# A change to a kernel

A Trainium2 kernel in raw Bass. Each change is traced through the code before it is run; then its result is given, and at the end why.

## The inputs

From the reference program:

~~~python
D_MODEL = 2048
BATCH = 1
SEQ = 256
DEPTH = 1
GRID_W = 64
CTX_LEN = 256
MIX_WIDTH = D_MODEL
DA_HEADS = 8
DA_QK_DIM = 64
DA_V_DIM = 2 * DA_QK_DIM
DA_WIDTH = DA_HEADS * DA_V_DIM
NA_HEADS = 8
NA_HEAD_DIM = 128
NA_WIDTH = NA_HEADS * NA_HEAD_DIM
NA_WIN_ROWS = 8
NA_WIN_COLS = 16
Q_BLOCK = 128
ROPE_BASE = 10000.0
NORM_EPS = 1e-6
SUBLN_EPS = 1e-5
IN_COLS = 4 * DA_WIDTH + 4 * NA_WIDTH
NA_OFF = 4 * DA_WIDTH
CHUNK = 64
D_MIX = D_MODEL
D_CONV = D_MIX // 2
D_MLSTM = D_MIX - D_CONV
CONV_K = 3
M_HEADS = 8
M_HEAD_DIM = D_MLSTM // M_HEADS
D_IN = 3 * D_CONV + 4 * D_MLSTM + 2 * M_HEADS
PEER_HEADS = 8
N_KEYS = 128
N_EXPERTS = N_KEYS * N_KEYS
PEER_TOPK = 16
PEER_QDIM = 256
PEER_HALF = PEER_QDIM // 2
PEER_BLOCK = 128
ALPHA = (2 * DEPTH) ** 0.25
BETA = (8 * DEPTH) ** -0.25
LN_EPS = 1e-5
_drawn_inputs = setup_inputs
def setup_inputs(seed=0):
    out = dict(first_inputs(seed))
    for name, value in second_inputs(seed + 1).items():
        if name != "x":
            out[name + "_2"] = value
    return out
def setup_inputs(seed=0):
    import zlib
    import numpy as np
    out = dict(_drawn_inputs(seed))
    spreads = {}
    factors = {'norm_g': 8.0,
     'b_mod': 3.572,
     'lam_q1': 8.0,
     'lam_k1': 8.0,
     'lam_q2': 3.851,
     'lam_k2': 8.0,
     'subln_g': 8.0,
     'rpb': 8.0,
     'ln_in_b_2': 4.67,
     'conv_b_2': 8.0,
     'mh_norm_g_2': 5.159,
     'ln1_b_2': 5.065,
     'ln2_b_2': 5.616}
    for name, (base, spread) in spreads.items():
        noise = np.random.default_rng([zlib.crc32(name.encode()), seed]).standard_normal(out[name].shape)
        drawn = base * np.exp(spread * noise) if base else spread * noise
        out[name] = __import__('jax').numpy.asarray(drawn.astype(out[name].dtype))
    for name, factor in factors.items():
        out[name] = (out[name] * factor).astype(out[name].dtype)
    return out
~~~

## The kernel

This version passes the check below. Parts that the changes do not touch are left out, as marked.

~~~python
import concourse.bass as bass
from concourse import mybir
from contextlib import ExitStack, contextmanager
T = 256
D = 2048
P = 128
KT = D // P
TT = T // P
WA = 1024
HEADS = 8
SLAB = 1024
LAMBDA_INIT = 0.2
MASKED = -1e30
ALPHA = 2 ** 0.25
N_KEYS = 128
# ... lines 16 to 26 left out
def peer_block_kernel(nc, io):
    F, R = mybir.dt.float32, mybir.dt.float32r
# ... lines 29 to 32 left out
    ds = bass.ds
# ... lines 34 to 37 left out
    def sem(name):
        used.append(nc.alloc_semaphore(name=name))
        return used[-1]
# ... lines 41 to 51 left out
    with ctx:
# ... lines 53 to 125 left out
        def chain(eng, name):
            if name not in chains:
                chains[name] = [sem(name), 0]
# ... lines 129 to 141 left out
        v_view = io["v"].rearrange("(i j) (a c) -> (j a) i c", j=N_KEYS, a=2)
# ... lines 143 to 185 left out
        with ExitStack() as first:
            def buf(name, shape, dt=F, where=first):
                return where.enter_context(nc.sbuf_tensor(name, shape, dt))
# ... lines 189 to 200 left out
            with ExitStack() as ph:
# ... lines 202 to 212 left out
                x_in = [sem(f"x_in{i}") for i in range(4)]
                c_in = sem("c_in")
                exp_c, silu_c, sq, rms_asked, rms_given, normed = (
                    sem(n) for n in ("exp_c", "silu_c", "sq", "rms_asked", "rms_given", "normed"))
                tr, tr_out, mod_out, lam_asked, lam_given, affine, x_round = (
                    sem(n) for n in ("tr", "tr_out", "mod_out", "lam_asked", "lam_given", "affine", "x_round"))
                with stage() as blk:
# ... lines 220 to 301 left out
                    def _(pe):
                        pe.sem_inc(multiplied, 2)
                        pe.wait_ge(silu_c, 1)
                        def mod_tiles(first_tile, last_tile):
                            with loop(pe, last_tile - first_tile, 2) as j:
                                for u in range(2):
                                    for half in range(2):
                                        s = 2 * u + half
                                        pe.wait_ge(raw_ready[s], j * 8 + (8 * first_tile + 16))
                                        for k in range(8):
                                            kk = 8 * half + k
                                            last = pe.matmul(PS[:, 7, ds(j * 2 + 2 * (first_tile + u), 2)],
# ... lines 314 to 327 left out
            def project(half_name, q_sb, k_sb, v_sb, g_sb, rope, nxt, ph, more_loads):
# ... lines 329 to 331 left out
                acc_free, copied, permuted, perm_free = (sem(f"{x}_{n}") for x in ("acc_free", "copied", "permuted", "perm_free"))
                staged = buf(f"staged_{n}", [P, 2, T], F, ph)
                roped = buf(f"roped_{n}", [P, 2, 2, T], F, ph)
                with stage() as blk:
# ... lines 336 to 370 left out
                    def _(dve):
# ... lines 372 to 374 left out
                        rotated = sem(f"rotated_{n}")
# ... lines 376 to 414 left out
            def attend_a(q_sb, k_sb, v_sb, ph):
# ... lines 416 to 423 left out
                head_in, s_used, scores, mx, nm, exps, recips, recl, p1s, attn, attnT, attnT_sb, pv, o_out = (
                    sem("a_" + x) for x in names)
                with stage() as blk:
# ... lines 427 to 436 left out
                    def _(pe):
                        with loop(pe, HEADS, 2) as h:
# ... lines 439 to 449 left out
                            def values(e):
# ... lines 451 to 458 left out
                                for c in range(4):
                                    last = pe.matmul(PS[:, 6 + t, 0:P], atT[:, t, c * P:(c + 1) * P],
                                                     v_sb[:, c, ds(h * P + w * P, P)], start=(c == 0), stop=(c == 3))
# ... lines 462 to 501 left out
                    def _(act):
                        act.preload_act_table(ACT.Exp)
                        with loop(act, HEADS, 2) as h:
# ... lines 505 to 514 left out
                            def copy_o(e):
                                w, t = e // 2, e % 2
                                act.wait_ge(pv, h * 2 + (e + 1))
                                act.activation(o_a[:, t, ds(h * P + w * P, P)], PS[:, 6 + t, 0:P], ACT.Copy).then_inc(o_out, 1)
# ... lines 519 to 530 left out
            def attend_b(q_sb, k_sb, v_sb, bias, ph):
# ... lines 532 to 538 left out
                head_in, s_used, scores, biased, mx, exps, recips, attnT, attnT_sb, pv, o_out, masked = (
                    sem("b_" + x) for x in names)
                scale = float(P) ** -0.5
                with stage() as blk:
                    @blk.gpsimd
                    def _(pool):
                        clear_last_stage(pool)
                        pool.sem_inc(s_used, 4)
                        m = na_mask[:, None, :].broadcast_to([P, 4, 64])
# ... lines 548 to 557 left out
                    def _(pe):
                        with loop(pe, HEADS, 2) as h:
# ... lines 560 to 567 left out
                            def values(e):
# ... lines 569 to 576 left out
                                for c in range(4):
                                    last = pe.matmul(PS[:, 6 + t, 0:P], atT[:, t, c * P:(c + 1) * P],
                                                     v_sb[:, c, ds(h * P + w * P, P)], start=(c == 0), stop=(c == 3))
# ... lines 580 to 616 left out
                    def _(act):
                        act.preload_act_table(ACT.Exp)
                        with loop(act, HEADS, 2) as h:
# ... lines 620 to 628 left out
                            def copy_o(e):
# ... lines 630 to 632 left out
                                act.activation(o_b[:, t, ds(h * P + w * P, P)], PS[:, 6 + t, 0:P], ACT.Copy,
# ... lines 634 to 646 left out
            def gate(g_sb, o_sb, norm, ph, n):
                ex = buf(f"ex_{n}", [P, TT, WA], F, ph)
                one, two, ssq, asked, given = (sem(f"{x}_{n}") for x in ("g_exp", "g_silu", "g_ssq", "g_asked", "g_given"))
                if norm:
                    ss = buf("ss", [P, 3, TT * HEADS], F, ph)
                    sub_g = buf("sub_g", [P, P], F, ph)
                    loaded = sem("sub_g_in")
                with stage() as blk:
# ... lines 655 to 666 left out
                    def _(dve):
# ... lines 668 to 677 left out
                        if norm:
# ... lines 679 to 682 left out
                            step(dve.tensor_tensor(o3, o3, ss[:, 0, :, None].broadcast_to([P, TT * HEADS, P]), ALU.mult))
                            step(dve.scalar_tensor_tensor(o3, o3, 1.0 - LAMBDA_INIT,
                                                          sub_g[:, None, :].broadcast_to([P, TT * HEADS, P]), ALU.mult, ALU.mult))
                        dve.tensor_tensor(o_sb[:, :, :], o_sb[:, :, :], ex[:, :, :], ALU.mult)
            for n in ("a", "b"):
                with ExitStack() as ph:
# ... lines 689 to 693 left out
                    if n == "b":
                        bias = buf("bias", [P, TT, HEADS, T], F, ph)
                        bias_in = sem("bias_in")
# ... lines 697 to 716 left out
            with ExitStack() as ph:
# ... lines 718 to 724 left out
                tr, rnd, cp, diag_made, gate_mm, gate_out, xin, gated, resid, squared, asked, given, prod = (
                    sem(x + "_1") for x in ("tr", "rnd", "cp", "diag_made", "gate_mm", "gate_out", "xin", "gated", "resid",
                                            "squared", "asked", "given", "prod"))
                m0 = split_at["out"]
                with stage() as blk:
# ... lines 730 to 786 left out
                    def _(dve):
# ... lines 788 to 801 left out
                        with loop(dve, 4, 2) as c:
                            for u in range(2):
# ... lines 804 to 806 left out
                                for t in range(TT):
                                    i = dve.tensor_tensor(tmp[:, t, :], PS[:, 4 + 2 * u + t, :],
                                                          gate_b[:, ds(c * 512 + u * 512, 512)], ALU.mult)
                                i.then_inc(gated, 1)
                                dve.wait_ge(gated, c + (u + 3))
                                for t in range(TT):
                                    hh = h_buf[:, t, ds(c * 512 + u * 512, 512)]
# ... lines 814 to 829 left out
        def buf2(name, shape, dt=F, where=second):
            return where.enter_context(nc.sbuf_tensor(name, shape, dt))
# ... lines 832 to 839 left out
        with ExitStack() as ph:
# ... lines 841 to 850 left out
            tr, rnd, cp, par_in, wg_round, wg_split, gates_done, zeroed, c_copied, conv, conv_free, acc_free, vo_free = (
                sem(x + "_2") for x in ("tr", "rnd", "cp", "par_in", "wg_round", "wg_split", "gates_done", "zeroed", "c_copied",
                                        "conv", "conv_free", "acc_free", "vo_free"))
            m0 = split_at["in2"]
            with stage() as blk:
# ... lines 856 to 932 left out
                def _(dve):
# ... lines 934 to 939 left out
                    with loop(dve, HEADS, 2) as j:
                        for u in range(2):
# ... lines 942 to 946 left out
                            def tap(n):
                                return cv[:, n, ds(j + u, 1)]
# ... lines 949 to 972 left out
        with ExitStack() as ph:
# ... lines 974 to 988 left out
            (g_abs, g_exp, g_ln, g_dve, g_tr, g_rows, g_b, g_em, g_trb, g_col, par_in, head_in, s_used, scores, tri, exps, wts, nums,
             num_sb, dens, hms, o_exp, asked, given, ymr, tr, rnd, cp, neg_made) = (
                sem(x + "_3") for x in ("g_abs", "g_exp", "g_ln", "g_dve", "g_tr", "g_rows", "g_b", "g_em", "g_trb", "g_col",
# ... lines 992 to 994 left out
            with stage() as blk:
# ... lines 996 to 1007 left out
                def _(act):
# ... lines 1009 to 1021 left out
                    with loop(act, HEADS, 2) as h:
                        for w in range(2):
                            act.wait_ge(tri, h + (w + 1))
                            a0, a1 = colb[:, 0, 0, ds(h + w, 1)], colb[:, 1, 0, ds(h + w, 1)]
# ... lines 1026 to 1081 left out
                def _(dve):
# ... lines 1083 to 1104 left out
                    with loop(dve, HEADS, 2) as h:
# ... lines 1106 to 1113 left out
                        for w in range(2):
# ... lines 1115 to 1118 left out
                            dve.tensor_tensor(den[:, w, 1, :], den[:, w, 0, :], colb[:, :, 1, ds(h + w, 1)].rearrange("p t o -> p (t o)"),
# ... lines 1120 to 1139 left out
                    step(dve.tensor_tensor(ex[:, :, :], ex[:, :, :], mh_g[:, None, :].broadcast_to([P, TT, WA]), ALU.mult))
# ... lines 1141 to 1154 left out
        with ExitStack() as ph:
            par = [buf2(f"parb{i}", [P, D], F, ph) for i in range(2)]
            par_in, acc_free, resid, asked, given, stored, ready = (
                sem(x + "_4") for x in ("par_in", "acc_free", "resid", "asked", "given", "stored", "ready"))
            m0 = split_at["out2"]
            with stage() as blk:
# ... lines 1161 to 1188 left out
                def _(dve):
                    step = chain(dve, "dve_out2")
                    dve.sem_inc(acc_free, 2)
                    with loop(dve, 4, 2) as c:
                        for u in range(2):
# ... lines 1194 to 1196 left out
                            for t in range(TT):
                                hh = h_buf[:, t, ds(c * 512 + u * 512, 512)]
# ... lines 1199 to 1209 left out
        def buf3(name, shape, dt=F, where=top):
            return where.enter_context(nc.sbuf_tensor(name, shape, dt))
        pick = buf3("pick", [P, 3, T])
        hT = top.enter_context(ExitStack())
        h_hi_at = nc.sbuf_base
        h_hi = buf3("h2_hi", [P, KT, T], R, hT)
        h_lo = buf3("h2_lo", [P, KT, T], R, hT)
        with ExitStack() as ph:
            qp = buf3("qp", [P, 2 * HEADS, T], F, ph)
            keys = buf3("keys", [P, 2 * HEADS, N_KEYS], F, ph)
            sv = buf3("sv", [P, TT, 2 * HEADS, TOPK], F, ph)
            si = buf3("si", [P, TT, 2 * HEADS, TOPK], F, ph)
            ts = buf3("ts", [P, TT, HEADS, TOPK], F, ph)
            gt = buf3("gt", [P, TT, HEADS, TOPK], F, ph)
            gs = buf3("gs", [P, TT, HEADS, 2], F, ph)
            eid = buf3("eid", [P, TT, 2, HEADS, TOPK], F, ph)
            t8 = buf3("t8", [P, TT, TOPK], F, ph)
            i8 = buf3("i8", [P, TT, TOPK], U32, ph)
            rest = buf3("rest", [P, TT, 256], F, ph)
            cand = buf3("cand", [P, TT, 256], F, ph)
            abu = buf3("abu", [P, TT, 2, TOPK], U32, ph)
            abf = buf3("abf", [P, TT, 2, TOPK], F, ph)
            eq = buf3("eq", [P, TT, 2, 256], F, ph)
            tr, rnd, cp, keys_in, acc_free, s_done, s_free, tk, sh, g_exp, g_ready, p_tr, p_out = (
                sem(x + "_5") for x in ("tr", "rnd", "cp", "keys_in", "acc_free", "s_done", "s_free", "tk", "sh", "g_exp",
                                        "g_ready", "p_tr", "p_out"))
            m0 = split_at["wq"]
            with stage() as blk:
                @blk.sync
                def _(sp):
                    sp.dma_start(keys[:, :, :], io["keys"]).then_inc(keys_in, 16)
                    load_slabs(sp, src_wq, base["wq"], NRAW, N_WQ)
                    load_slabs(sp, src_u, base["u"], 0, NRAW)
                @blk.gpsimd
                def _(pool):
                    clear_last_stage(pool)
                @blk.tensor
                def _(pe):
                    transpose_in(pe, h_buf, None, cp, tr, banks=(0, 1))
                    pe.wait_ge(cp, 8)
                    with loop(pe, 2 * HEADS, 2) as j:
                        for u in range(2):
                            pe.wait_ge(acc_free, j + (u + 1))
                            for half in range(2):
                                feature_slab(pe, PS[:, 2 + u, 0:T], j * 2, m0 + 2 * u + half, half, h_hi, h_lo, slice(0, T))
                    pe.wait_ge(acc_free, 2 + 2 * HEADS)
                    pe.wait_ge(keys_in, 16)
                    for hp in range(2 * HEADS):
                        pe.wait_ge(s_free, hp + 1)
                        for t in range(TT):
                            last = pe.matmul(PS[:, 4 + hp % 2, t * N_KEYS:(t + 1) * N_KEYS], qp[:, hp, t * P:(t + 1) * P],
                                             keys[:, hp, :], start=True, stop=True)
                        last.then_inc(s_done, 1)
                    pe.wait_ge(g_ready, 1)
                    for a in range(3):
                        for t in range(TT):
                            src = gt[:, t, :, :] if a == 2 else eid[:, t, a, :, :]
                            last = pe.transpose(PS[:, a, t * P:(t + 1) * P], src.rearrange("p h k -> p (h k)"), ident)
                    last.then_inc(p_tr, 1)
                @blk.scalar
                def _(act):
                    transposed_round(act, tr, h_hi, rnd, banks=(0, 1))
                    act.sem_inc(acc_free, 2)
                    with loop(act, 2 * HEADS, 2) as j:
                        for u in range(2):
                            for s in range(2):
                                round_slab(act, j * 2, m0 + 2 * u + s + 1)
                            act.wait_ge(multiplied, j * 2 + (2 + m0 + 2 * u + 2))
                            act.activation(qp[:, j + u, :], PS[:, 2 + u, 0:T], ACT.Copy).then_inc(acc_free, 1)
                    act.wait_ge(sh, 1)
                    act.activation(gt[:, :, :, :], gt[:, :, :, :], ACT.Exp).then_inc(g_exp, 1)
                    act.wait_ge(p_tr, 1)
                    act.activation(pick[:, :, :], PS[:, 0:3, 0:T], ACT.Copy).then_inc(p_out, 1)
                @blk.vector
                def _(dve):
                    step = chain(dve, "dve_top")
                    transposed_split(dve, h_hi, h_lo, rnd, cp, banks=(0, 1))
                    with loop(dve, N_WQ, NRAW) as i:
                        for s in range(NRAW):
                            split_slab(dve, i, m0 + s + 1)
                    dve.sem_inc(s_free, 2)
                    low = -3.0e38
                    def top16(src, n, values_of, count, first):
# ... lines 1293 to 1298 stand in the diff
                        for t in range(TT):
                            dve.max_index(i8[:, t, 0:8], t8[:, t, 0:8], src[t])
                            i = dve.match_replace(rest[:, t, 0:n], t8[:, t, 0:8], src[t], low)
                        after(i, first + 2)
                        for t in range(TT):
                            i = dve.max(t8[:, t, 8:16], rest[:, t, 0:n])
                        after(i, first + 3)
                        for t in range(TT):
                            i = dve.max_index(i8[:, t, 8:16], t8[:, t, 8:16], rest[:, t, 0:n])
                        after(i, first + 4)
# ... lines 1309 to 1314 stand in the diff
                            dve.tensor_copy(sv[:, :, j + u, :], t8[:, :, :])
                            dve.tensor_copy(si[:, :, j + u, :], i8[:, :, :]).then_inc(tk, 1)
                            dve.wait_ge(tk, j * 5 + (5 * u + 5))
                    b0 = 5 * 2 * HEADS
                    per = 9
                    iota16 = cst[:, C_IOTA:C_IOTA + TOPK]
                    with loop(dve, HEADS) as h:
                        def after(i, k):
                            i.then_inc(tk, 1)
                            dve.wait_ge(tk, h * per + (b0 + k))
                        for t in range(TT):
                            s0 = sv[:, t, h * 2, :][:, :, None].broadcast_to([P, TOPK, TOPK])
                            s1 = sv[:, t, h * 2 + 1, :][:, None, :].broadcast_to([P, TOPK, TOPK])
                            i = dve.tensor_tensor(cand[:, t, :].rearrange("p (a b) -> p a b", a=TOPK), s0, s1, ALU.add)
                        after(i, 1)
                        top16([cand[:, t, :] for t in range(TT)], 256, None, lambda k: h * per + (b0 + k), 1)
                        dve.tensor_copy(ts[:, :, h, :], t8[:, :, :])
                        dve.tensor_scalar(abu[:, :, 0, :], i8[:, :, :], 4, None, ALU.logical_shift_right)
                        after(dve.tensor_scalar(abu[:, :, 1, :], i8[:, :, :], 15, None, ALU.bitwise_and), 6)
                        after(dve.tensor_copy(abf[:, :, :, :], abu[:, :, :, :]), 7)
                        for t in range(TT):
                            for half in range(2):
                                e3 = eq[:, t, half, :].rearrange("p (k a) -> p k a", k=TOPK)
                                i = dve.tensor_tensor(e3, abf[:, t, half, :][:, :, None].broadcast_to([P, TOPK, TOPK]),
                                                      iota16[:, None, :].broadcast_to([P, TOPK, TOPK]), ALU.is_equal)
                        after(i, 8)
                        for t in range(TT):
                            for half in range(2):
                                e3 = eq[:, t, half, :].rearrange("p (k a) -> p k a", k=TOPK)
                                i = dve.tensor_tensor(e3, e3, si[:, t, h * 2 + half, :][:, None, :].broadcast_to([P, TOPK, TOPK]),
                                                      ALU.mult)
                        after(i, 9)
                        for t in range(TT):
                            for half in range(2):
                                e3 = eq[:, t, half, :].rearrange("p (k a) -> p k a", k=TOPK)
                                dve.tensor_reduce(eid[:, t, half, h, :], e3, X, ALU.add)
                    for t in range(TT):
                        i = dve.tensor_tensor(gt[:, t, :, :], ts[:, t, :, :], ts[:, t, :, 0:1].broadcast_to([P, HEADS, TOPK]),
                                              ALU.subtract)
                    i.then_inc(sh, 1)
                    dve.wait_ge(g_exp, 1)
                    step(dve.tensor_reduce(gs[:, :, :, 0], gt[:, :, :, :], X, ALU.add))
                    step(dve.reciprocal(gs[:, :, :, 1], gs[:, :, :, 0]))
                    for t in range(TT):
                        i = dve.tensor_tensor(gt[:, t, :, :], gt[:, t, :, :], gs[:, t, :, 1:2].broadcast_to([P, HEADS, TOPK]),
                                              ALU.mult)
                    i.then_inc(g_ready, 1)
        wt = buf3("wt", [P, N_KEYS, T])
        acc_free = sem("acc_free_u")
        m0 = split_at["u"]
        with stage() as blk:
            @blk.sync
            def _(sp):
                load_slabs(sp, src_u, base["u"], NRAW, N_U)
                load_slabs(sp, src_v, base["v"], 0, NRAW)
            @blk.gpsimd
            def _(pool):
                clear_last_stage(pool)
            @blk.tensor
            def _(pe):
                with loop(pe, N_KEYS, 2) as j:
                    for u in range(2):
                        pe.wait_ge(acc_free, j + (u + 1))
                        for half in range(2):
                            feature_slab(pe, PS[:, u, 0:T], j * 2, m0 + 2 * u + half, half, h_hi, h_lo, slice(0, T))
            @blk.scalar
            def _(act):
                act.preload_act_table(ACT.Gelu)
                act.sem_inc(acc_free, 2)
                with loop(act, N_KEYS, 2) as j:
                    for u in range(2):
                        for s in range(2):
                            round_slab(act, j * 2, m0 + 2 * u + s + 1)
                        act.wait_ge(multiplied, j * 2 + (2 + m0 + 2 * u + 2))
                        act.activation(wt[:, j + u, :], PS[:, u, 0:T], ACT.Gelu).then_inc(acc_free, 1)
            @blk.vector
            def _(dve):
                with loop(dve, N_U, NRAW) as i:
                    for s in range(NRAW):
                        split_slab(dve, i, m0 + s + 1)
        GT = 4
# ... lines 1396 to 1402 stand in the diff
                def _(pool):
                    clear_last_stage(pool)
                    pool.sem_inc(weighed, 2)
# ... lines 1406 to 1414 stand in the diff
                    with loop(dve, T // GT, 2) as g:
                        for u in range(2):
                            for t in range(GT):
                                tok = ds(g * GT + (u * GT + t), 1)
                                i = dve.tensor_scalar(row_hot[:, u, t, :], iota, pick[:, 0, tok], pick[:, 2, tok],
                                                      ALU.is_equal, ALU.mult)
                            i.then_inc(rows_made, 1)
                        for u in range(2):
                            dve.wait_ge(dense, g + (u + 1))
                            w = wt[:, :, ds(g * GT + u * GT, GT)]
                            dve.tensor_tensor(w, w, PS[:, 2 + u, :].rearrange("p (t j) -> p j t", t=GT), ALU.mult).then_inc(weighed, 1)
                @blk.tensor
                def _(pe):
                    with loop(pe, T // GT, 2) as g:
                        for u in range(2):
                            pe.wait_ge(rows_made, g + (u + 1))
                            pe.wait_ge(cols_made, g + (u + 1))
                            for t in range(GT):
                                last = pe.matmul(PS[:, 2 + u, t * N_KEYS:(t + 1) * N_KEYS], row_hot[:, u, t, :],
                                                 col_hot[:, u, t, :], start=True, stop=True)
                            last.then_inc(dense, 1)
        with ExitStack() as ph:
            wj_hi = [buf3(f"wj_hi{i}", [P, T], R, ph) for i in range(2)]
            wj_lo = [buf3(f"wj_lo{i}", [P, T], R, ph) for i in range(2)]
            hb = nc.alloc_sbuf_tensor_at("hb", [P, TT, D], F, offset=h_hi_at)
            par = [nc.alloc_sbuf_tensor_at(f"parc{i}", [P, D], F, offset=h_hi_at + (TT + i) * D * 4) for i in range(2)]
            wj_round, wj_split, late_in, ff_done, asked, given, ready, out_done = (
                sem(x + "_6") for x in ("wj_round", "wj_split", "late_in", "ff_done", "asked", "given", "ready", "out_done"))
            m0 = split_at["v"]
            with stage() as blk:
                @blk.sync
                def _(sp):
                    load_slabs(sp, src_v, base["v"], NRAW, N_V)
                    for t in range(TT):
                        sp.wait_ge(ready, t + 1)
                        sp.dma_start(io["out"][t * P:(t + 1) * P, :], hb[:, t, :]).then_inc(out_done, 16)
                    sp.wait_ge(out_done, 32)
                @blk.gpsimd
                def _(pool):
                    clear_last_stage(pool)
                    pool.dma_start(hb[:, :, :], h_dram).then_inc(late_in, 16)
                    for i, name in enumerate(("ln2_g", "ln2_b")):
                        pool.dma_start(par[i][:, :], bcast(io[name])).then_inc(late_in, 16)
                def split_weights(act, dve, j, u):
                    n = u if j is None else j + u
                    if act is not None:
                        act.wait_ge(multiplied, 2 + m0 - 4 + 2 * u + 2 if j is None else j * 2 + (2 + m0 - 4 + 2 * u + 2))
                        act.activation(wj_hi[u % 2][:, :], wt[:, n, :], ACT.Copy).then_inc(wj_round, 1)
                    if dve is not None:
                        dve.wait_ge(wj_round, n + 1)
                        dve.tensor_tensor(wj_lo[u % 2][:, :], wt[:, n, :], wj_hi[u % 2][:, :].bitcast(F), ALU.subtract)\
                           .then_inc(wj_split, 1)
                @blk.scalar
                def _(act):
                    def pair(j, last):
                        for u in range(2):
                            split_weights(act, None, j, u)
                            for s in range(2):
                                if not (last and u == 1 and s == 1):
                                    round_slab(act, None if j is None else j * 2, m0 + 2 * u + s + 1)
                    with loop(act, N_KEYS - 2, 2) as j:
                        pair(j, False)
                    for u in range(2):
                        split_weights(act, None, None, N_KEYS - 2 + u)
                        for s in range(2 - u):
                            round_slab(act, None, m0 + 2 * (N_KEYS - 2 + u) + s + 1)
                    for t in range(TT):
                        act.wait_ge(asked, t + 1)
                        act.activation(mv[:, t, 3:4], mv[:, t, 2:3], ACT.Sqrt).then_inc(given, 1)
                @blk.vector
                def _(dve):
                    step = chain(dve, "dve_last")
                    with loop(dve, N_KEYS - 2, 2) as j:
                        for u in range(2):
                            split_weights(None, dve, j, u)
                            for s in range(2):
                                split_slab(dve, j * 2, m0 + 2 * u + s + 1)
                    for u in range(2):
                        split_weights(None, dve, None, N_KEYS - 2 + u)
                        for s in range(2 - u):
                            split_slab(dve, None, m0 + 2 * (N_KEYS - 2 + u) + s + 1)
# ... lines 1496 to 1506 left out
                def _(pe):
                    def expert_slab(j, m, n, a, first, last_one):
# ... lines 1509 to 1511 left out
                        for t in range(TT):
                            tok = slice(t * P, (t + 1) * P)
                            for c in range(2):
                                col = slice(c * 512, (c + 1) * 512)
                                last = mm3(pe, PS[:, 4 * t + 2 * a + c, :], (wj_hi[n % 2][:, tok], wj_lo[n % 2][:, tok]),
                                           (w_hi[m % 2][:, col], w_lo[m % 2][:, col]), first, last_one)
# ... lines 1518 to 1521 left out
                    with loop(pe, N_KEYS - 4, 2) as j:
# ... lines 1523 to 1525 left out
                    for n in range(N_KEYS - 2, N_KEYS):
                        for a in range(2):
                            expert_slab(None, m0 + 2 * n + a, n, a, False, n == N_KEYS - 1)
# ... lines 1529 to 1532 left out
def constants():
# ... lines 1534 to 1549 left out
    j, col = (p % 64)[:, None], np.arange(64)[None, :]
    c0 = np.clip(j - 8, 0, 48)
    c[:, C_NAMASK:C_NAMASK + 64] = np.where((col >= c0) & (col < c0 + 16), 0.0, MASKED)
# ... lines 1553 to 1564 left out
def lay_out(i):
# ... lines 1566 to 1571 left out
    return {
# ... lines 1573 to 1587 left out
        "keys": i["peer_keys_2"][0].reshape(2 * HEADS, N_KEYS, P).transpose(2, 0, 1),
        "w_out2_s": token_slabs(i["w_out_2"][0]), "wq_s": feature_slabs(i["peer_wq_2"][0]),
        "u_s": np.ascontiguousarray(i["peer_u_2"][0].reshape(N_KEYS, N_KEYS, 2, 8, P).transpose(1, 2, 4, 3, 0)).reshape(2 * N_KEYS, P, SLAB),
# ... lines 1591 to 1607 left out
~~~

## The check

Each version is built for the chip and then run in the instruction-level simulator with its race detector on. The run must end, and the outputs must be finite and agree with the reference within bounds. A version can fail by a data race, a semaphore race, a deadlock, NaN or inf, wrong values, a read of memory that it has not written, or a refusal by the build. The simulator fills memory that was never written with NaN and refuses most reads of bytes that still belong to an earlier tile.

## Change 1, to the kernel above

~~~diff
--- before.py
+++ after.py
@@ -1293,6 +1293,7 @@
                         def after(i, k):
                             i.then_inc(tk, 1)
                             dve.wait_ge(tk, count(k))
+                            dve.wait_ge(tk, 1)
                         for t in range(TT):
                             i = dve.max(t8[:, t, 0:8], src[t])
                         after(i, first + 1)
@@ -1309,6 +1310,7 @@
                     with loop(dve, 2 * HEADS, 2) as j:
                         for u in range(2):
                             dve.wait_ge(s_done, j + (u + 1))
+                            dve.wait_ge(s_done, 1)
                             top16([PS[:, 4 + u, t * N_KEYS:(t + 1) * N_KEYS] for t in range(TT)], N_KEYS, None,
                                   lambda k: j * 5 + k, 5 * u)
                             dve.sem_inc(s_free, 1)
@@ -1396,7 +1398,9 @@
         with ExitStack() as ph:
             row_hot = buf3("row_hot", [P, 2, GT, N_KEYS], F, ph)
             col_hot = buf3("col_hot", [P, 2, GT, N_KEYS], F, ph)
-            rows_made, cols_made, dense, weighed = (sem(x) for x in ("rows_made", "cols_made", "dense", "weighed"))
+            col_of = buf3("col_of", [P, 2, GT], F, ph)
+            rows_made, cols_made, dense, weighed, col_in = (
+                sem(x) for x in ("rows_made", "cols_made", "dense", "weighed", "col_in"))
             iota = cst[:, C_IOTA:C_IOTA + N_KEYS]
             with stage() as blk:
                 @blk.gpsimd
@@ -1406,9 +1410,10 @@
                     with loop(pool, T // GT, 2) as g:
                         for u in range(2):
                             pool.wait_ge(weighed, g + (u + 1))
+                            pool.tensor_copy(col_of[:, u, :], pick[:, 1, ds(g * GT + u * GT, GT)]).then_inc(col_in, 1)
+                            pool.wait_ge(col_in, g + (u + 1))
                             for t in range(GT):
-                                i = pool.tensor_scalar(col_hot[:, u, t, :], iota, pick[:, 1, ds(g * GT + (u * GT + t), 1)], None,
-                                                       ALU.is_equal)
+                                i = pool.tensor_scalar(col_hot[:, u, t, :], iota, col_of[:, u, t:t + 1], None, ALU.is_equal)
                             i.then_inc(cols_made, 1)
                 @blk.vector
                 def _(dve):
~~~

### Trace

1. Hunks in order.
 - Hunk 1: in `after` inside `top16`, adds `dve.wait_ge(tk, 1)` behind `dve.wait_ge(tk, count(k))`.
 - Hunk 2: adds `dve.wait_ge(s_done, 1)` behind `dve.wait_ge(s_done, j + (u + 1))`, ahead of reads of PSUM banks 4 and 5.
 - Hunk 3: adds SBUF buffer `col_of` [P, 2, 4] F in `ph` and semaphore `col_in`.
 - Hunk 4: on pool, adds a copy from `pick[:, 1, ...]` to `col_of[:, u, :]` that raises `col_in`, then a wait. The scalar of the `col_hot` instruction now comes from `col_of[:, u, t:t+1]`.

2. Hunk 1: can the new wait block? In the first loop `count` is `j * 5 + k` with `first = 5 * u`. At j=0, u=0 the first `after` asks 0+1 = 1; the copied `si` later raises 5. At j=8, u=1 the first value is 40+6 = 46. At j=14, u=1 the targets are 76 to 79, then 80. In the head loop the first `top16` target is 80+2 = 82 and the last is at h=7: 63+80+5 = 148. Every target is at least 1, and the printed increments only raise `tk`, so the preceding wait already implies the new one. It weakens nothing, because the stronger wait stays.

3. Hunk 2: `s_done` rises once per `hp` on PE. The existing wait asks 1 at j=0, u=0; 10 at j=8, u=1; 16 at j=14, u=1. The new wait asks 1 after each of these. `sem_inc(s_free, 1)` still follows `top16`, whose last `after` has completed the reads of the PSUM slice. Closed by `dve.wait_ge(s_done, j + (u + 1))`.

4. Hunk 3, space and life. `col_of` takes 2 * 4 * 4 = 32 bytes per partition, in the same stack as `row_hot` and `col_hot`, 4096 bytes each. The full total needs left-out allocations, and growth is small. It leaves with `ph`, so `wj_hi` and `wj_lo` start where they did before; `hb` and `parc` use the fixed `h_hi_at`. `col_in` comes from `sem(...)`, which appends it to `used` like its four neighbours. The bodies of `stage` and `clear_last_stage` are left out, so how `used` is recycled is not shown.

5. Hunk 4, index: does `col_of` hold the right tokens? At g=0, u=0 the source is columns 0 to 3; g=0, u=1 gives 4 to 7. At g=30, u=1 it is 124 to 127, and at g=62, u=1 it is 252 to 255, inside T=256. The old scalar index was `g * GT + (u * GT + t)`, which equals the start plus t. `col_of[:, u, t:t+1]` picks element t, shape [P, 1]. Source and destination are both [P, 4] float32, so the values are bit-for-bit the old ones, barring special patterns irrelevant to column indices.

6. Legality: all of `col_of`, `pick`, `iota` and `col_hot` are in SBUF. The Trainium skill's GPSIMD reference lists `tensor_copy` as a common operation and bars only PSUM. The scalar remains a float32 per-partition operand.

7. Read after write on pool: can the first `tensor_scalar` see stale or unwritten `col_of`? The copy carries `.then_inc(col_in, 1)` and the next line is `pool.wait_ge(col_in, g + (u + 1))`. Trip values: group 0 raises to 1 and asks 1; group 31 raises to 32 and asks 32; group 63 raises to 64 and asks 64. Only pool raises it, once per group, so no other increment can meet the wait and no cycle forms. By the GPSIMD page, a write's completion means that the data has landed. Both halves are written before their own first read.

8. Write after read: does group n's copy overwrite `col_of[u]` while group n-2 still reads it? `weighed` starts at 2 and group n asks n+1, so DVE has weighed groups 0 to n-2. At n=2 the wait for 3 needs group 0 weighed; that needs `dense` ≥ 1, and PE waits `cols_made` ≥ 1, raised by group 0's last `tensor_scalar`. At n=63 the wait asks 64, needing group 61. Earlier scalars t=0..2 carry no increment. Each core takes the queue in order on its own 16 partitions, and every operand here is partition-local with the same partitions. The single increment waits for all eight cores' shares of the last instruction, which each reached after t=0..2. Closed by `pool.wait_ge(weighed, g + (u + 1))`.

9. Other accesses to `pick`: ACT wrote it in the earlier routing stage. In this stage the printed code only reads it, DVE through rows 0 and 2 and pool through row 1. The new copy reads the same row as before, in the same stage. Readers do not conflict. Shared-port waiting between DVE and GpSimd costs time only.

10. Weighing: the two DVE waits are implied by stronger ones. The riskiest new access is the read of `col_of` as a scalar after a pool write, closed by `pool.wait_ge(col_in, g + (u + 1))`; its reuse is closed by the `weighed` chain. Residual doubt is the unseen space total and semaphore recycling. The forecast is that the version passes.

Verdict before the run: it passes the check (chance of passing: 95 in 100).

### Result

The version passed the check.

## Why change 1 passed

A near version was refused by the build:

~~~text
AssertionError: tensor_tensor on nc.gpsimd: is_equal with in0 dt.float32, in1 dt.float32 and out dt.float32 has no Pool-engine datapath: with a floating-point out the Pool engine runs only pow, or add, subtract and mult on floating-point inputs (neuron-cc: NCC_IBIR766 "the Pool engine only supports pow/add/subtract/mult for float TensorTensor", or NCC_IXCG966 / NCC_IXCG083 when in0 is a 32- or 64-bit integer); use nc.vector.tensor_tensor
  line 1606, in kernel: peer_block_kernel(nc, io)
  line 1404, in peer_block_kernel: @blk.gpsimd
  line 1412, in _: pool.tensor_tensor(col_hot[:, u, :, :], iota[:, None, :].broadcast_to([P, GT, N_KEYS]), col,
~~~

From that version to this one:

~~~diff
--- before.py
+++ after.py
@@ -1399,5 +1399,7 @@
             row_hot = buf3("row_hot", [P, 2, GT, N_KEYS], F, ph)
             col_hot = buf3("col_hot", [P, 2, GT, N_KEYS], F, ph)
-            rows_made, cols_made, dense, weighed = (sem(x) for x in ("rows_made", "cols_made", "dense", "weighed"))
+            col_of = buf3("col_of", [P, 2, GT], F, ph)
+            rows_made, cols_made, dense, weighed, col_in = (
+                sem(x) for x in ("rows_made", "cols_made", "dense", "weighed", "col_in"))
             iota = cst[:, C_IOTA:C_IOTA + N_KEYS]
             with stage() as blk:
@@ -1409,7 +1411,9 @@
                         for u in range(2):
                             pool.wait_ge(weighed, g + (u + 1))
-                            col = pick[:, 1, ds(g * GT + u * GT, GT)][:, :, None].broadcast_to([P, GT, N_KEYS])
-                            pool.tensor_tensor(col_hot[:, u, :, :], iota[:, None, :].broadcast_to([P, GT, N_KEYS]), col,
-                                               ALU.is_equal).then_inc(cols_made, 1)
+                            pool.tensor_copy(col_of[:, u, :], pick[:, 1, ds(g * GT + u * GT, GT)]).then_inc(col_in, 1)
+                            pool.wait_ge(col_in, g + (u + 1))
+                            for t in range(GT):
+                                i = pool.tensor_scalar(col_hot[:, u, t, :], iota, col_of[:, u, t:t + 1], None, ALU.is_equal)
+                            i.then_inc(cols_made, 1)
                 @blk.vector
                 def _(dve):
~~~

The place most likely to break is the Pool comparison that builds `col_hot`. The near version wrote it as `pool.tensor_tensor(...)` with `ALU.is_equal` and float32 in and out, and the build refused it. The message gives the rule: with a floating-point out, the Pool engine runs only pow, or add, subtract and mult on floating-point inputs in that instruction. This version uses `pool.tensor_scalar(col_hot[:, u, t, :], iota, col_of[:, u, t:t + 1], None, ALU.is_equal)`, the form that the passing kernel already had. Its acceptance is shown by the result, not by a skill page.

The scalar now comes from a fresh Pool write, so ordering matters too. The copy carries `.then_inc(col_in, 1)`, and `pool.wait_ge(col_in, g + (u + 1))` asks 1 for the first group and 64 for the last, each met only by that group's copy. Reuse of a half is held by `pool.wait_ge(weighed, g + (u + 1))`: group 2 asks 3, which needs group 0 weighed, hence its `dense` and `cols_made`. Dropping the `col_in` wait was not run.

The trace in hindsight. Steps 7 and 8 decided the forecast: the `col_in` counts 1, 32 and 64 and the `weighed` chain recount correctly. Step 6 checked memories, the copy and the scalar's dtype, but never asked whether Pool may run `is_equal` in the instruction used, which is the rule that refused the near version. Step 4 left the space total and the recycling of `used` open because those lines are left out; the result settles both for the build and the simulator, not for a chip.

To carry over. When a comparison on `nc.gpsimd` with a floating-point out is rewritten, check the instruction form as well as the operation: `is_equal` was refused in `tensor_tensor` and accepted in `tensor_scalar`. If its scalar is first copied by Pool, check the wait on that copy and what frees the buffer.
